# A change to a kernel

A Trainium2 kernel in raw Bass. Each change is traced through the code before it is run; then its result is given, and at the end why.

## The inputs

From the reference program:

~~~python
D_MODEL = 1024
BATCH = 1
SEQ = 256
DEPTH = 2
CHUNK = 64
EXPAND = 2
D_INNER = EXPAND * D_MODEL
POOL_WINDOWS = (2, 4, 8, 16)
N_POOL_GROUPS = len(POOL_WINDOWS)
POOL_GROUP = D_INNER // N_POOL_GROUPS
HGRN_HEAD_DIM = 128
HGRN_HEADS = D_INNER // HGRN_HEAD_DIM
N_MIXERS = 2
N_POOL_LAYERS = (DEPTH + 1) // 2
N_HGRN_LAYERS = DEPTH // 2
EPS = 1e-6
DEPTH_2 = 1
GRID_W = 64
CTX_LEN = 256
HEAD_DIM = 64
ATT_W = D_MODEL // 2
NA_HEADS = ATT_W // HEAD_DIM
NA_ROWS_MAX = 8
NA_COLS = 16
NA_QCOLS = 16
SG_W = D_MODEL // 4
SG_GROUPS = 4
SG_CHUNK = 128
CV_W = D_MODEL // 4
CV_GROUPS = 4
CV_KERNEL = 31
MIX_W = ATT_W + SG_W + CV_W
N_IN = 3 * ATT_W + 2 * SG_W + 2 * CV_W
D_FF = 256 * ((8 * D_MODEL // 3 + 255) // 256)
FFN_KERNEL = 3
NEG_INF = -1e30
_drawn_inputs = setup_inputs
def setup_inputs(seed=0):
    out = dict(first_inputs(seed))
    for name, value in second_inputs(seed + 1).items():
        if name != "x":
            out[name + "_2"] = value
    return out
def setup_inputs(seed=0):
    import zlib
    import numpy as np
    out = dict(_drawn_inputs(seed))
    spreads = {}
    factors = {'norm1_g_2': 5.311,
     'na_rpb_2': 8.0,
     'sg_norm_g_2': 8.0,
     'sg_norm_b_2': 24.314,
     'sg_b_2': 4.881,
     'cv_b_2': 64.0,
     'cv_norm_g_2': 57.764,
     'cv_norm_b_2': 180.524,
     'norm2_g_2': 3.556,
     'ffn_conv_b_2': 23.274}
    for name, (base, spread) in spreads.items():
        noise = np.random.default_rng([zlib.crc32(name.encode()), seed]).standard_normal(out[name].shape)
        drawn = base * np.exp(spread * noise) if base else spread * noise
        out[name] = __import__('jax').numpy.asarray(drawn.astype(out[name].dtype))
    for name, factor in factors.items():
        out[name] = (out[name] * factor).astype(out[name].dtype)
    return out
~~~

## The kernel

This version passes the check below. Parts that the changes do not touch are left out, as marked.

~~~python
from contextlib import ExitStack
import concourse.bass as bass
from concourse import mybir
P = 128
TOK = 256
D = 1024
KD = D // P
INNER = 2048
KI = INNER // P
HEADS = KI
ATT = 512
NA_HEADS = 8
# ... lines 13 to 34 left out
    def up(self, instruction, *key, by=1):
        instruction.then_inc(self.h, by)
        self.n += by
        if key:
            self.table[(self.name,) + key] = self.n
        return self.n
# ... lines 41 to 60 left out
class Unit:
    def __init__(self, parts, k0, c0):
        self.parts, self.k0, self.c0 = parts, k0, c0
        self.k, self.n = parts[0].shape[1], sum(p.shape[2] for p in parts)
        self.width = self.k * self.n
class Kernel:
# ... lines 67 to 71 left out
    def at(self, offset, name, shape, dt=F32):
        return self.nc.alloc_sbuf_tensor_at(name, [P] + shape, dt, offset=offset)
# ... lines 74 to 77 left out
        return (n * (1 if dt == U8 else 4) + 31) // 32 * 32
    def new(self, name, shape, dt=F32):
        t = self.at(self.top, name, shape, dt)
        self.top += self.size(shape, dt)
        assert self.top <= self.nc.sbuf_usable_end, (name, self.top)
        return t
    def memory(self):
        nc, new = self.nc, self.new
        self.top = (nc.sbuf_base + 63) // 64 * 64
        raw_at = self.top
        self.raw = [new(f"raw{j}", [UNIT]) for j in range(RAWS)]
        self.w_lo = [self.at(raw_at + j * UNIT * 4, f"w_lo{j}", [UNIT], F32R) for j in range(RAWS)]
# ... lines 90 to 97 stand in the diff
        self.sel = new("sel", [2, P])
        self.tables = [new(f"table{n}", [w]) for n, w in enumerate(self.TABLES)]
        self.s_pad = new("s_pad", [KD, 32])
        self.ada = new("ada", [3, 512])
        self.lb = new("lb", [4, KI])
        self.mask_diag = new("mask_diag", [P], U8)
        self.mask_level = new("mask_level", [7, 64], U8)
        self.rstd = new("rstd", [2, TOK])
        self.eps = new("eps", [2])
        self.nstat = new("nstat", [2, 8])
        self.stats = new("stats", [2, 8])
        self.soft = new("soft", [4, 4])
        self.hstat = new("hstat", [3, 2, 4])
        K, base = 1024, self.top
        def at(kb, name, shape, dt=F32):
            assert base + int(kb * K) + self.size(shape, dt) <= nc.sbuf_usable_end, name
            return self.at(base + int(kb * K), name, shape, dt)
# ... lines 115 to 163 left out
        self.QT = at(40, "QT", [4, TOK])
        self.WS = self.rstd[:, :, :].rearrange("p a (b q) -> p (a b) q", b=2)
        self.ada_raw += [at(74 + 8 * n, f"ada_raw{3 + n}", [UNIT]) for n in range(2)]
        self.EE = [self.at(x_at + 2 * n * K, f"EE{n}", [512]) for n in range(4)]
        self.PT = [self.at(x_at + (8 + 4 * n) * K, f"PT{n}", [4, TOK]) for n in range(2)]
        self.PT += [at(90 + 4 * n, f"PT{2 + n}", [4, TOK]) for n in range(2)]
        self.m_row = at(56, "m_row", [D])
        self.h_shift = at(60, "h_shift", [D])
        self.h_gain = at(64, "h_gain", [D])
        self.e_row = at(68, "e_row", [D])
        self.XN3 = at(16, "XN3", [2, D])
        self.last_row = at(24, "last_row", [D])
        self.GP = [at(28 + 2.25 * j, f"GP{j}", [2, TOK + 2]) for j in range(2)]
# ... lines 177 to 182 stand in the diff
        self.bias_dram = nc.dram_tensor("bias", (P, 2 * NA_HEADS * TOK), F32, kind="Internal").ap()
        bank = self.stack.enter_context
        self.acc = [bank(nc.psum_tensor(f"acc{b}", [P, 512], F32)) for b in range(4)]
        self.misc = [bank(nc.psum_tensor(f"misc{b}", [P, 512], F32)) for b in range(4)]
        def signal(name):
            return Signal(nc, self.stack, name, self.table)
        self.raw_in = [signal(f"raw_in{j}") for j in range(RAWS)]
        self.hi_done = signal("hi_done")
        self.lo_done = signal("lo_done")
        self.unit_over = signal("unit_over")
        self.tile_done = signal("tile_done")
        self.acc_free = [signal(f"acc_free{b}") for b in range(4)]
        self.V = signal("vector_step")
        self.A = signal("scalar_step")
# ... lines 197 to 200 left out
        self.gain_in = {n: signal(f"gain_in_{n}") for n in ("first", "out", "ctx", "final", "in2", "ffn", "end")}
# ... lines 202 to 212 left out
    def slabs(self):
# ... lines 214 to 219 left out
        self.unit, self.slab, self.tiles_of, self.last_of = [], [], {}, {}
        uses, t, turn = [0] * 4, 0, 0
        def slab(tiles, *units, banks=None):
            nonlocal t, turn
            u = len(self.slab)
            self.slab.append(list(range(len(self.unit), len(self.unit) + len(units))))
            self.unit += units
            self.tiles_of[u] = tiles_of(tiles, banks)
            return u
        def tiles_of(tiles, banks=None):
# ... lines 230 to 243 left out
        for g in range(4):
            slab(2, *by_k(pool_in, g * 512))
            slab(4, *by_column(pool_in, INNER + g * 512))
            grp = h["pool_w_grp"][0][g:g + 1].rearrange("a (k p) n -> p (a k) n", k=4)
            slab(4, *by_k(grp, 0))
        self.u_pool_out = slab(2, *by_k(pool_out, 0))
        slab(2, *by_k(pool_out, 512))
        self.u_query, self.u_forget, self.u_wide = [], [], []
        for p in range(PAIRS):
            if p == 0:
                values = by_k(hgrn_in, 2 * INNER)
                early = slab(0, values[0])
                self.u_query.append(slab(2, Unit([hgrn_in[:, :, 0:256]], 0, 0), banks=(0, 1)))
                self.u_forget.append(slab(2, Unit([hgrn_in[:, :, INNER:INNER + 256]], 0, 0), banks=(0, 1)))
                self.u_wide.append(slab(2, values[1], banks=(2, 3)))
                self.slab[self.u_wide[0]] = self.slab[early] + self.slab[self.u_wide[0]]
                turn = 0
            else:
                self.u_query.append(slab(2, *by_column(hgrn_in, p * 256, 256)))
                self.u_forget.append(slab(2, *by_column(hgrn_in, INNER + p * 256, 256)))
                self.u_wide.append(slab(2, *by_k(hgrn_in, (2 + p % 2) * INNER + p // 2 * 512)))
        out = [by_k(hgrn_out, c * 512) for c in range(2)]
        self.u_hgrn_out = slab(2, *out[0][0:3])
        slab(2, *out[1][0:3])
        for c in range(2):
            self.slab[self.u_hgrn_out + c] += self.slab[slab(0, out[c][3])]
        self.u_k = slab(8, *by_column(w_in2, 512))
        self.u_cv = slab(4, *by_column(w_in2, 2048))
        self.u_sg = slab(4, *by_column(w_in2, 1536))
        self.u_v = slab(4, *by_k(w_in2, 1024))
        self.u_q = slab(4, *by_column(w_in2, 0))
        self.s_banks, self.o_bank = [(turn + n) % 4 for n in (1, 2, 3)], turn % 4
        self.tiles_of["att"] = tiles_of(4, (self.o_bank,) * 4)
        self.u_out2 = slab(2, *by_k(w_out2, 0), banks=self.s_banks[0:2])
        slab(2, *by_k(w_out2, 512), banks=(self.s_banks[2], self.o_bank))
        self.u_up, self.u_down = [], []
        for i in range(12):
            if i < 11:
                self.u_up.append(slab(4, *[Unit([w_up[:, :, m * DFF + i * 256:m * DFF + i * 256 + 256]], 0, m * 256)
                                           for m in range(2)]))
            if i:
                self.u_down.append(slab(0, Unit([w_down[:, 2 * i - 2:2 * i, :]], 2 * i - 2, 0)))
        self.split = -1
    def first(self, u, n=0):
        return self.slab[u][n]
    def load(self, v):
        sp, s, j = self.nc.sync, self.unit[v], v % RAWS
# ... lines 291 to 297 left out
    def over(self, signal, v):
        self.table[("over", v)] = (signal.name, signal.n)
    def wait_over(self, eng, v):
        name, n = self.table.get(("over", v), ("tile_done", 1))
        eng.wait_ge((self.tile_done if name == "tile_done" else self.unit_over).h, n)
    def hi(self, v):
        if v >= len(self.unit):
            return
        act, j, w = self.nc.scalar, v % RAWS, self.unit[v].width
# ... lines 307 to 309 left out
        self.hi_done.up(act.activation(self.w_hi[v % RING][:, 0:w], self.raw[j][:, 0:w], ACT.Copy), v)
    def lo(self, v):
        if v >= len(self.unit):
            return
        dve, j, w = self.nc.vector, v % RAWS, self.unit[v].width
# ... lines 315 to 317 left out
    def unit_ready(self, v):
        if v > self.split:
            self.nc.tensor.wait_ge(self.lo_done.h, self.lo_done[v])
            self.split = v
    def weights(self, v):
        s = self.unit[v]
        return [w[:, 0:s.width].rearrange("p (k n) -> p k n", k=s.k)
                for w in (self.w_hi[v % RING], self.w_lo[v % RAWS])]
    def project(self, u, n, col, X, K, ready=None):
        pe, (xh, xl) = self.nc.tensor, X
        t, b, use = self.tiles_of[u][n]
        v = next(v for v in self.slab[u] if self.unit[v].c0 <= col < self.unit[v].c0 + self.unit[v].n)
        (wh, wl), c = self.weights(v), col - self.unit[v].c0
        self.unit_ready(v)
        if use:
            pe.wait_ge(self.acc_free[b].h, use)
        o = self.acc[b][:, 0:TOK]
        for k in range(K):
            if ready:
                ready(k)
# ... lines 338 to 343 stand in the diff
        pe, (xh, xl) = self.nc.tensor, X
        K = K or sum(self.unit[v].k for v in units)
        for v in units:
            s, (wh, wl) = self.unit[v], self.weights(v)
            first, last = s.k0 == 0, s.k0 + s.k == K
            self.unit_ready(v)
            for half, n in enumerate(tiles):
                t, b, use = self.tiles_of[u][n]
                if use and first:
                    pe.wait_ge(self.acc_free[b].h, use)
                o, ts, c = self.acc[b][:, 0:width], slice(half * P, half * P + P), col - s.c0
                for k in range(s.k):
                    if ready:
                        ready(half, s.k0 + k)
                    x, y = xh[:, s.k0 + k, ts], xl[:, s.k0 + k, ts]
                    end = last and k == s.k - 1
                    pe.matmul(o, x, wh[:, k, c:c + width], start=first and k == 0, stop=False)
                    pe.matmul(o, x, wl[:, k, c:c + width], start=False, stop=False)
                    m = pe.matmul(o, y, wh[:, k, c:c + width], start=False, stop=end)
                if last:
                    assert self.tile_done.up(m) == t
                    self.over(self.tile_done, v)
            if not last:
                self.unit_over.up(m)
                self.over(self.unit_over, v)
            if between:
                between(v)
    def complete(self, eng, u, n):
        t, b, _ = self.tiles_of[u][n]
        eng.wait_ge(self.tile_done.h, t)
        return b
    def freed(self, u, n, instruction):
        instruction.then_inc(self.acc_free[self.tiles_of[u][n][1]].h, 1)
    def wait_freed(self, eng, u, n):
        _, b, use = self.tiles_of[u][n]
        eng.wait_ge(self.acc_free[b].h, use + 1)
# ... lines 380 to 397 left out
        self.A.up(self.nc.scalar.activation(junk, src, ACT.Square, bias=0.0,
                                            accum_out=self.nstat[:, half, (c or 0):(c or 0) + 1]),
                  "square", name, half, c or 0)
    def dve_part(self, name, half):
        dve = self.nc.vector
        dve.wait_ge(self.A.h, self.A["square", name, half, 0])
        self.V.up(dve.tensor_scalar(self.nstat[:, half, 2:3], self.nstat[:, half, 0:1], 1.0 / D, EPS, ALU.mult,
                                    ALU.add), "part", name, half)
# ... lines 406 to 418 left out
    def dve_scale(self, name, half, src, dst, gain, shift=None, parts=2):
        dve, wide = self.nc.vector, D // parts
        for c in range(parts):
            f = slice(c * wide, c * wide + wide)
            n = self.V.up(dve.scalar_tensor_tensor(out=dst[:, half, f], in0=src[:, half, f],
                                                   scalar=self.nstat[:, half, 4:5], in1=gain[:, f],
                                                   op0=ALU.mult, op1=ALU.mult), "scaled", name, half, c)
            if shift is not None:
                dve.wait_ge(self.V.h, n)
                self.V.up(dve.tensor_tensor(dst[:, half, f], dst[:, half, f], shift[:, f], ALU.add),
# ... lines 429 to 444 left out
    def act_high(self, name, half, c, hi):
        act = self.nc.scalar
        act.wait_ge(self.T.h, self.T["turned", name, half, c])
        self.A.up(act.activation(hi[:, 4 * c:4 * c + 4, half * P:half * P + P], self.turned(name, half, c), ACT.Copy),
# ... lines 449 to 459 left out
    def both_ready(self, name):
        def wait(k):
            if k % 4 == 0:
                self.nc.tensor.wait_ge(self.V.h, self.V["xl", name, 1, k // 4])
        return wait
# ... lines 465 to 489 left out
    def pool_start(self):
# ... lines 491 to 494 left out
        G.up(pool.affine_select(out=ident[:, :], in_=ident[:, :], compare_op=ALU.not_equal, fill=1.0,
                                base=0, pattern=[[-1, P]], channel_multiplier=1), "ident")
# ... lines 497 to 499 left out
        for n in range(4):
            w = 2 << n
            for c0, c1 in ((0, 256), (256, 384)):
                bb = band[:, n, c0:c1]
                pool.wait_ge(G.h, m)
                t = G.up(pool.affine_select(out=bb, in_=bb, compare_op=ALU.is_ge, fill=0.0, base=0,
                                            pattern=[[1, c1 - c0]], channel_multiplier=-1))
                pool.wait_ge(G.h, t)
                G.up(pool.affine_select(out=bb, in_=bb, compare_op=ALU.is_ge, fill=0.0, base=w - 1,
                                        pattern=[[-1, c1 - c0]], channel_multiplier=1), "band")
# ... lines 510 to 525 left out
    def dve_start(self):
        dve, V = self.nc.vector, self.V
# ... lines 528 to 539 left out
        self.dve_low("x", 0, 0, self.XH, self.XL)
        self.dve_low("x", 0, 1, self.XH, self.XL)
        self.lo(0)
        self.dve_low("x", 1, 0, self.XH, self.XL)
        self.dve_low("x", 1, 1, self.XH, self.XL)
# ... lines 545 to 550 left out
        for n in range(4):
            f = V.up(dve.tensor_scalar(self.first_of[:, n, :], self.iota_i[:, :], float(2 << n), 0.5 ** (n + 1),
                                       ALU.min, ALU.mult))
# ... lines 554 to 557 left out
        f = V.up(dve.tensor_tensor(self.band[:, :, 0:16], self.band[:, :, 0:16], self.first_of[:, :, :], ALU.mult))
# ... lines 559 to 574 left out
    def dve_bounds(self):
        dve, V, lb = self.nc.vector, self.V, self.lb
        dve.wait_ge(self.A.h, self.A["bounds"])
        t = V.up(dve.tensor_tensor(lb[:, 2, :], lb[:, 0, :], lb[:, 1, :], ALU.add))
# ... lines 579 to 581 left out
        V.up(dve.tensor_tensor(lb[:, 3, :], lb[:, 0, :], lb[:, 2, :], ALU.mult))
        t = V.up(dve.tensor_tensor(lb[:, 1, :], lb[:, 1, :], lb[:, 2, :], ALU.mult))
        dve.wait_ge(V.h, t)
        t = V.up(dve.tensor_tensor(lb[:, 0, :], lb[:, 3, :], lb[:, 1, :], ALU.add))
# ... lines 586 to 588 left out
        V.up(dve.tensor_scalar(lb[:, 1, :], lb[:, 0, :], -1.0, 1.0, ALU.mult, ALU.add), "lb")
    def act_start(self):
        act, A = self.nc.scalar, self.A
# ... lines 592 to 597 left out
        self.act_high("x", 0, 0, self.XH)
        self.act_high("x", 0, 1, self.XH)
        self.hi(0)
        self.act_high("x", 1, 0, self.XH)
        self.act_high("x", 1, 1, self.XH)
# ... lines 603 to 646 left out
    def dve_ada(self, g):
# ... lines 648 to 650 left out
        self.V.up(dve.tensor_tensor(self.ada[:, g, :], self.misc[1][:, :], self.ada[:, g, :], ALU.add),
# ... lines 652 to 689 left out
    def pool_bias(self):
# ... lines 691 to 698 left out
        for a in range(2):
            for r in range(2):
                u = 4 + 4 * a + 2 * r
                pool.wait_ge(self.tile_done.h, self.tiles_of[u][0][0])
# ... lines 703 to 707 left out
                pool.wait_ge(self.tile_done.h, self.tiles_of[u + 1][0][0])
# ... lines 709 to 714 left out
    def pe_pool(self):
        pe, X = self.nc.tensor, (self.XH, self.XL)
        for g in range(4):
            u = 3 * g
            self.project_tokens(u, (0, 1), self.slab[u], 0, 512, X, self.half_ready("x") if g == 0 else None,
                                self.pe_between)
            for n in range(4):
                self.project(u + 1, n, n * P, X, KD)
# ... lines 723 to 739 left out
            for n in range(4):
                self.project(u + 2, n, n * P, (self.p_hi, self.p_lo), 4)
            self.pe_between(self.first(u + 2))
    def act_pool(self):
        act = self.nc.scalar
        for g in range(4):
# ... lines 746 to 749 left out
            for half in range(2):
                b = self.complete(act, u, half)
                self.freed(u, half, act.activation(self.v_tok[:, half, :], self.acc[b][:, :], ACT.Copy))
            self.hi(self.first(u, 1) + RING)
            for n in range(2):
                act.wait_ge(self.T.h, self.T["pooled", g, n])
                pt = self.misc[2 + n][:, :].rearrange("p (k t) -> p k t", k=2)
                if g:
                    act.wait_ge(self.tile_done.h, self.tiles_of[u - 1][3][0])
                self.A.up(act.activation(self.p_hi[:, 2 * n:2 * n + 2, :], pt, ACT.Copy), "p_hi", g, n)
            if g:
                act.wait_ge(self.V.h, self.V["m_lo", 4 * g - 1])
            for n in range(4):
                b = self.complete(act, u + 1, n)
                self.freed(u + 1, n, act.activation(self.sg[:, n, :], self.acc[b][:, 0:TOK], ACT.Silu, bias=0.0))
# ... lines 765 to 769 left out
            for n in range(4):
                self.wait_freed(act, u + 2, n)
                self.A.up(act.activation(self.MH[:, 4 * g + n, :], self.sg[:, n, :], ACT.Copy), "m_hi", 4 * g + n)
# ... lines 773 to 777 left out
        dve, V = self.nc.vector, self.V
# ... lines 779 to 900 left out
        dve, V, AT, misc = self.nc.vector, self.V, self.AT[h], self.misc
# ... lines 902 to 938 left out
        act, A = self.nc.scalar, self.A
# ... lines 940 to 953 left out
        dve, V = self.nc.vector, self.V
# ... lines 955 to 998 left out
        dve, V, QK, DD = self.nc.vector, self.V, self.QK[p % 2], self.DD
# ... lines 1000 to 1019 left out
    def pe_hgrn(self):
        X = (self.XH, self.XL)
# ... lines 1022 to 1048 left out
    def act_hgrn(self):
        act, A, acc = self.nc.scalar, self.A, self.acc
# ... lines 1051 to 1101 left out
        dve, V = self.nc.vector, self.V
# ... lines 1103 to 1246 left out
    def dve_out1(self):
# ... lines 1248 to 1278 left out
        dve.wait_ge(self.tile_done.h, self.tiles_of[u0 + 1][1][0])
# ... lines 1280 to 1282 left out
        for half in range(2):
            for c in range(2):
                self.dve_low("in2", half, c, self.XH, self.XL)
        self.lo(self.first(u0, 3) + RING)
        self.lo(self.first(u0 + 1, 3) + RING)
    def sp_second(self):
        sp, h = self.nc.sync, self.h
        sp.wait_ge(self.tile_done.h, self.tiles_of[self.u_hgrn_out + 1][1][0])
# ... lines 1291 to 1304 left out
        self.sp_stream(self.first(self.u_k) + 8, self.first(self.u_up[0]) + 1)
        for a in range(KD + 6, 3 * KD):
            self.ada_load(a)
        sp.wait_ge(self.tile_done.h, self.tiles_of["att"][3][0])
        self.gain_in["ffn"].up(sp.dma_start(self.h_gain[:, :], self.spread("norm2_g_2", 0, D, P)), "all", by=16)
        self.sp_stream(self.first(self.u_up[0]) + 1, self.first(self.u_up[0]) + 4)
        self.gain_in["end"].up(sp.dma_start(self.last_row[:, :], self.spread("final_norm_g_2", 0, D, P)), "all", by=16)
        self.sp_stream(self.first(self.u_up[0]) + 4, len(self.unit))
    def pe_in2(self):
        pe, X, HC = self.nc.tensor, (self.XH, self.XL), (self.HCH, self.HCL)
        k, cv, sg, v, q = self.u_k, self.u_cv, self.u_sg, self.u_v, self.u_q
        for n in range(4):
            self.project(k, n, n * P, HC, KD)
# ... lines 1318 to 1321 left out
        for n in range(4):
            self.project(k, 4 + n, n * P, X, KD, self.both_ready("in2") if n == 0 else None)
        for n in range(4):
            self.project(cv, n, n * P, X, KD)
# ... lines 1326 to 1329 left out
        for n in range(2):
            self.project(sg, n, n * P, X, KD)
        self.project_tokens(sg, (2, 3), self.slab[sg][1:], 256, 256, X)
        self.project_tokens(v, (0, 1), self.slab[v], 0, 512, X)
        self.project_tokens(v, (2, 3), self.slab[v], 0, 512, HC)
# ... lines 1335 to 1342 left out
        for n in range(4):
            self.project(q, n, n * P, X, KD)
    def act_in2(self):
        act, A, acc = self.nc.scalar, self.A, self.acc
        k, cv, sg, v, q = self.u_k, self.u_cv, self.u_sg, self.u_v, self.u_q
        for n in range(4, 8):
            b = self.complete(act, k, n)
            self.freed(k, n, act.activation(self.KT[:, n - 4, 0:TOK], acc[b][:, 0:TOK], ACT.Copy))
            if n in (5, 7):
                self.hi(self.first(k, n // 2 - 2) + RING)
        for f in range(2):
            b = self.complete(act, cv, 2 + f)
            self.freed(cv, 2 + f, act.activation(self.CA[:, f, :], acc[b][:, 0:TOK], ACT.Sigmoid, bias=0.0))
        for f in range(2):
            self.hi(self.first(cv, f) + RING)
        for n in range(2):
            b = self.complete(act, sg, n)
            self.freed(sg, n, act.activation(self.U[:, n, :], acc[b][:, 0:TOK], ACT.Gelu_apprx_tanh, bias=0.0))
        self.hi(self.first(sg, 0) + RING)
        for n in range(2):
            b = self.complete(act, sg, 2 + n)
            self.freed(sg, 2 + n, act.activation(self.VG[:, n, :], acc[b][:, 0:TOK], ACT.Gelu_apprx_tanh, bias=0.0))
# ... lines 1365 to 1369 left out
        for n in range(4):
            b = self.complete(act, v, n)
            self.freed(v, n, act.activation(self.VV[:, n, :], acc[b][:, :], ACT.Copy))
        for n in range(2):
            self.hi(self.first(v, n) + RING)
        for n in range(4):
            b = self.complete(act, q, n)
            self.freed(q, n, act.activation(self.QT[:, n, :], acc[b][:, 0:TOK], ACT.Copy, scale=0.125))
            if n == 1:
                act.wait_ge(self.V.h, self.V["gated2"])
                A.up(act.activation(self.MIXH[:, 4:6, :], self.U[:, :, :], ACT.Copy), "mix_gate")
                self.hi(self.first(q, 0) + RING)
        self.hi(self.first(q, 1) + RING)
    def conv_taps(self, k0, k1):
        dve, V, u = self.nc.vector, self.V, self.u_cv
        for k in range(k0, k1):
            for f in range(2):
                w, x = self.param("cv_w_2", 2 * k + f), self.CP[:, f, k:k + TOK]
                if k == 0:
                    self.wait_freed(dve, u, f)
                    V.up(dve.tensor_scalar(self.CA[:, f, :], x, w, self.param("cv_b_2", f), ALU.mult, ALU.add),
                         "tap", k, f)
                else:
                    dve.wait_ge(V.h, V["tap", k - 1, f])
                    V.up(dve.scalar_tensor_tensor(out=self.CA[:, f, :], in0=x, scalar=w, in1=self.CA[:, f, :],
                                                  op0=ALU.mult, op1=ALU.add), "tap", k, f)
    def dve_in2(self):
        dve, V, acc = self.nc.vector, self.V, self.acc
# ... lines 1398 to 1402 left out
        for f in range(2):
            self.wait_freed(dve, cv, 2 + f)
            dve.wait_ge(V.h, z)
            b = self.complete(dve, cv, f)
            self.freed(cv, f, dve.tensor_tensor(self.CP[:, f, 15:15 + TOK], acc[b][:, 0:TOK], self.CA[:, f, :],
                                                ALU.mult))
# ... lines 1409 to 1415 left out
        for n in range(2):
# ... lines 1417 to 1422 left out
            V.up(dve.tensor_scalar(st[:, n, 0:1], st[:, n, 7:8], EPS, None, ALU.add), "var", n)
        for n in range(2):
# ... lines 1425 to 1428 left out
            t = V.up(dve.tensor_scalar(VG, VG, st[:, n, 6:7], st[:, n, 2:3], ALU.subtract, ALU.mult))
            dve.wait_ge(V.h, t)
            t = V.up(dve.tensor_tensor(VG, VG, self.SR[:, 0, :], ALU.mult))
            dve.wait_ge(V.h, t)
            V.up(dve.tensor_tensor(VG, VG, self.SR[:, 1, :], ALU.add), "vg", n)
# ... lines 1434 to 1440 left out
        t = V.up(dve.tensor_tensor(mv, mv, view(self.BS, 0, (P, 2), (0, 2), (1, P)), ALU.add))
        dve.wait_ge(V.h, t)
        V.up(dve.tensor_tensor(uv, uv, mv, ALU.mult), "gated2")
# ... lines 1444 to 1451 left out
    def score_bank(self, s, e):
        banks = [self.misc[0]] + [self.acc[b] for b in self.s_banks]
# ... lines 1454 to 1472 left out
    def pe_values(self, j):
        pe = self.nc.tensor
        t, b, use = self.tiles_of["att"][j]
        pe.wait_ge(self.A.h, self.A["turned", 2 * j + 1, 1])
        pe.wait_ge(self.acc_free[b].h, use)
        if j == 0:
            pe.wait_ge(self.V.h, self.V["cv_var"])
        for k in range(4):
            for e in range(2):
                m = pe.matmul(self.acc[b][64 * e:64 * e + 64, 0:TOK],
                              self.VV[:, k, (2 * j + e) * 64:(2 * j + e) * 64 + 64], self.PT[j % 2 * 2 + e][:, k, :],
                              start=k == 0, stop=k == 3)
        assert self.tile_done.up(m, "att", j) == t
    def pe_group_sum(self, name, src):
        self.T.up(self.nc.tensor.matmul(self.acc[self.o_bank][:, :], self.block64[:, :], src, start=True, stop=True),
# ... lines 1488 to 1520 left out
    def act_turned(self, s):
        act, j, h = self.nc.scalar, s // 2, s % 2
        act.wait_ge(self.T.h, self.T["e_read", s])
        if j > 1 and h == 0:
            act.wait_ge(self.tile_done.h, self.tiles_of["att"][j - 2][0])
        for e in range(2):
            self.A.up(act.activation(self.PT[j % 2 * 2 + e][:, :, h * P:h * P + P],
                                     self.misc[2 + e][:, :].rearrange("p (k t) -> p k t", k=4), ACT.Copy),
                      "turned", s, e)
    def act_finish(self, j):
        act, (t, b, _) = self.nc.scalar, self.tiles_of["att"][j]
        act.wait_ge(self.tile_done.h, t)
        self.A.up(act.activation(self.MIXH[:, j, :], self.acc[b][:, 0:TOK], ACT.Copy), "mix", j)
    def act_attention(self):
        act, A = self.nc.scalar, self.A
# ... lines 1536 to 1548 left out
        A.up(act.activation(rsf, rsf, ACT.Sqrt, bias=self.eps[:, 0:1], scale=1.0 / 64), "cv_root")
# ... lines 1550 to 1553 left out
        A.up(act.activation(self.MIXH[:, 6:8, :], self.CA[:, :, :], ACT.Copy), "mix_conv")
    def dve_softmax(self, s):
        dve, V, j, h = self.nc.vector, self.V, s // 2, s % 2
        dve.wait_ge(self.T.h, self.T["scores", s])
        for e in range(2):
            bias = view(self.BIAS, (h * NA_HEADS + 2 * j + e) * TOK + TOK - 1, (-1, TOK))
            S, n = self.score_bank(s, e), s % 2 * 2 + e
            t = V.up(dve.tensor_tensor(S[:, 0:TOK], S[:, 0:TOK], bias, ALU.add))
            dve.wait_ge(V.h, t)
            V.up(dve.tensor_reduce(self.soft[:, n, 0:1], S[:, :], AX_X, ALU.max, negate=True), "max", s, e)
    def dve_normalize(self, s):
        dve, V = self.nc.vector, self.V
        for e in range(2):
# ... lines 1567 to 1570 left out
            V.up(dve.tensor_scalar(self.EE[n][:, :], self.EE[n][:, :], self.soft[:, n, 2:3], None, ALU.mult), "p", s, e)
    def dve_finish(self, j):
        dve, (t, b, use) = self.nc.vector, self.tiles_of["att"][j]
        dve.wait_ge(self.A.h, self.A["mix", j])
        dve.tensor_tensor(self.MIXL[:, j, :], self.acc[b][:, 0:TOK], self.MIXH[:, j, :].bitcast(F32),
                          ALU.subtract).then_inc(self.acc_free[b].h, 1)
    def dve_attention(self):
        dve, V, v = self.nc.vector, self.V, self.first(self.u_out2)
# ... lines 1579 to 1582 left out
        for s in range(self.STEPS):
# ... lines 1584 to 1586 left out
            if s == 1:
                dve.wait_ge(self.T.h, self.T["group", "mean"])
                V.up(dve.scalar_tensor_tensor(out=caf, in0=self.acc[self.o_bank][:, :], scalar=-1.0 / 64, in1=caf,
                                              op0=ALU.mult, op1=ALU.add), "cv_mean")
                self.dve_ada(1)
            if s == 2:
                dve.wait_ge(self.T.h, self.T["group", "square"])
                V.up(dve.tensor_copy(rsf, self.acc[self.o_bank][:, :]), "cv_var")
# ... lines 1595 to 1602 left out
        t = V.up(dve.tensor_tensor(caf, caf, rsf, ALU.mult))
        dve.wait_ge(V.h, t)
        for f in range(2):
            V.up(dve.tensor_scalar(self.CA[:, f, :], self.CA[:, f, :], self.param("cv_norm_g_2", f),
                                   self.param("cv_norm_b_2", f), ALU.mult, ALU.add), "cv_scaled")
# ... lines 1608 to 1611 left out
    def pe_out2_part(self, c, ks):
        pe, u = self.nc.tensor, self.u_out2 + c
        for half in range(2):
            t, b, use = self.tiles_of[u][half]
            o, ts = self.acc[b][:, :], slice(half * P, half * P + P)
            if ks[0] == 4:
                pe.wait_ge(self.acc_free[b].h, use)
            for k in ks:
                v = self.first(u, k // 4)
                (wh, wl), x, y = self.weights(v), self.MIXH[:, k, ts], self.MIXL[:, k, ts]
                self.unit_ready(v)
                if c == 0 and half == 0:
                    self.mix_ready(k)
                pe.matmul(o, x, wh[:, k % 4, :], start=k == 4, stop=False)
                pe.matmul(o, x, wl[:, k % 4, :], start=False, stop=False)
                m = pe.matmul(o, y, wh[:, k % 4, :], start=False, stop=k == 7)
                if k == 3 and half == 1:
                    self.unit_over.up(m)
                    self.over(self.unit_over, v)
            if ks[-1] == 7:
                assert self.tile_done.up(m) == t
                self.over(self.tile_done, self.first(u, 1))
    def mix_ready(self, k):
        pe = self.nc.tensor
        if k < 4:
            _, b, use = self.tiles_of["att"][k]
            pe.wait_ge(self.acc_free[b].h, use + 1)
        else:
            pe.wait_ge(self.V.h, self.V["mix_gate" if k < 6 else "mix_conv"])
    def pe_out2(self):
# ... lines 1642 to 1652 left out
        pe.wait_ge(self.A.h, self.A["shift", "ffn"])
        self.pe_rows("ffn_gain", 2, 0, range(4), range(4))
        self.pe_out2_part(1, (3, 6, 7))
        for half in range(2):
            for c in range(2):
                self.pe_turn("ffn", half, c, self.XN3)
    def act_out2(self):
        act, u0 = self.nc.scalar, self.u_out2
        act.wait_ge(self.tile_done.h, self.tiles_of["att"][3][0])
        act.wait_ge(self.T.h, self.T["rows", "mix"])
        for c in range(2):
            self.A.up(act.activation(self.m_row[:, c * 512:c * 512 + 512], self.misc[c][:, :], ACT.Copy), "m_row")
        for c in range(2):
            self.A.up(act.activation(self.h_shift[:, c * 512:c * 512 + 512], self.misc[2 + c][:, :], ACT.Copy),
                      "shift", "ffn")
        self.hi(self.first(u0, 0) + RING)
        for half in range(2):
            act.wait_ge(self.V.h, self.V["added", u0, half])
            self.act_square("ffn", half, self.x_tok[:, half, 0:512], self.XN3[:, half, 0:512], 0)
        self.hi(self.first(u0, 1) + RING)
        act.wait_ge(self.T.h, self.T["rows", "ffn_gain"])
        for c in range(2):
            self.A.up(act.activation(self.e_row[:, c * 512:c * 512 + 512], self.misc[2 + c][:, :], ACT.Copy), "e_row")
        self.A.up(act.activation(self.eps[:, 1:2], self.eps[:, 0:1], ACT.Sqrt, bias=0.0))
        for half in range(2):
            act.wait_ge(self.V.h, self.V["added", u0 + 1, half])
            self.act_square("ffn", half, self.x_tok[:, half, 512:D], self.XN3[:, half, 512:D], 1)
            self.act_root("ffn", half, 2)
        for half in range(2):
            for c in range(2):
                self.act_high("ffn", half, c, self.XH)
        self.hi(self.first(u0 + 1, 0) + RING)
        self.hi(self.first(u0 + 1, 1) + RING)
    def add_scaled(self, u, half, c):
        dve, V, f = self.nc.vector, self.V, slice(c * 512, c * 512 + 512)
        b = self.complete(dve, u, half)
        ins = dve.tensor_tensor(self.Y[:, half, f], self.acc[b][:, :], self.m_row[:, f], ALU.mult)
        self.freed(u, half, ins)
        self.wait_freed(dve, u, half)
        V.up(dve.tensor_tensor(self.x_tok[:, half, f], self.Y[:, half, f], self.x_tok[:, half, f], ALU.add),
             "added", u, half)
    def dve_out2(self):
        dve, V, u0 = self.nc.vector, self.V, self.u_out2
        self.lo(self.first(u0, 0) + RING)
        for j in range(2):
            V.up(dve.memset(self.GP[j][:, :, :], 0.0), "gp")
        dve.wait_ge(self.A.h, self.A["m_row"])
        for half in range(2):
            self.add_scaled(u0, half, 0)
            self.dve_part("ffn", half)
        self.dve_gain_rows("ffn", self.h_gain, 0)
        for half in range(2):
            self.add_scaled(u0 + 1, half, 1)
        for half in range(2):
            self.dve_root("ffn", half)
            self.dve_scale("ffn", half, self.x_tok, self.XN3, self.h_gain, self.h_shift)
        for half in range(2):
            for c in range(2):
                self.dve_low("ffn", half, c, self.XH, self.XL)
        for n in (1, 2, 3):
# ... lines 1713 to 1720 stand in the diff
        self.unit_ready(v)
        pe.wait_ge(self.V.h, self.V["f_lo", i])
        for half in range(2):
            ts = slice(half * P, half * P + P)
            for c in range(2):
                o, f = self.misc[2 * half + c][:, :], slice(c * 512, c * 512 + 512)
                for k in range(2):
                    pe.matmul(o, xh[:, k, ts], wh[:, k, f], start=i == 0 and k == 0, stop=False)
                    pe.matmul(o, xh[:, k, ts], wl[:, k, f], start=False, stop=False)
                    m = pe.matmul(o, xl[:, k, ts], wh[:, k, f], start=False, stop=i == 10 and k == 1)
                if i == 10:
                    self.T.up(m, "down", half, c)
        if i < 10:
            self.unit_over.up(m, "down", i)
            self.over(self.unit_over, v)
    def pe_ffn(self):
        self.pe_up(0)
        for i in range(1, 11):
            self.pe_up(i)
            self.pe_down(i - 1)
        self.pe_down(10)
    def act_ffn(self):
        act, A, acc = self.nc.scalar, self.A, self.acc
        act.wait_ge(self.V.h, self.V["gp"])
        for i in range(11):
            u, GP, GC = self.u_up[i], self.GP[i % 2], self.GC[i % 2]
            for f in range(2):
# ... lines 1748 to 1761 stand in the diff
            if i:
                self.hi(self.first(self.u_down[i - 1]) + RING)
    def dve_ffn(self):
        dve, V, acc = self.nc.vector, self.V, self.acc
        for i in range(11):
            u, GP, GC = self.u_up[i], self.GP[i % 2], self.GC[i % 2]
            if i > 1:
                dve.wait_ge(V.h, V["f_lo", i - 2])
            for tap in range(3):
                for f in range(2):
# ... lines 1772 to 1777 stand in the diff
                    else:
                        dve.wait_ge(V.h, V["ffn_tap", i, tap - 1, f])
                        V.up(dve.scalar_tensor_tensor(out=GC[:, f, :], in0=GP[:, f, tap:tap + TOK], scalar=w,
                                                      in1=GC[:, f, :], op0=ALU.mult, op1=ALU.add),
# ... lines 1782 to 1790 stand in the diff
                                   ALU.subtract), "f_lo", i)
            if i:
                self.lo(self.first(self.u_down[i - 1]) + RING)
    def act_end(self):
        act = self.nc.scalar
        self.A.up(act.activation(self.eps[:, 1:2], self.eps[:, 0:1], ACT.Sqrt, bias=0.0))
        for half in range(2):
            for c in range(2):
                act.wait_ge(self.V.h, self.V["last", half, c])
                self.act_square("end", half, self.x_tok[:, half, c * 512:c * 512 + 512], self.XN3[:, half, c * 512:c * 512 + 512], c)
            self.act_root("end", half, 2)
    def dve_end(self):
        dve, V = self.nc.vector, self.V
        dve.wait_ge(self.gain_in["end"].h, self.gain_in["end"]["all"])
        for half in range(2):
            for c in range(2):
                f = slice(c * 512, c * 512 + 512)
                dve.wait_ge(self.T.h, self.T["down", half, c])
                t = V.up(dve.tensor_tensor(self.Y[:, half, f], self.misc[2 * half + c][:, :], self.e_row[:, f], ALU.mult))
                dve.wait_ge(V.h, t)
                V.up(dve.tensor_tensor(self.x_tok[:, half, f], self.Y[:, half, f], self.x_tok[:, half, f], ALU.add),
# ... lines 1812 to 1895 left out
~~~

## The check

Each version is built for the chip and then run in the instruction-level simulator with its race detector on. The run must end, and the outputs must be finite and agree with the reference within bounds. A version can fail by a data race, a semaphore race, a deadlock, NaN or inf, wrong values, a read of memory that it has not written, or a refusal by the build. The simulator fills memory that was never written with NaN and refuses most reads of bytes that still belong to an earlier tile.

## Change 1, to the kernel above

~~~diff
--- before.py
+++ after.py
@@ -90,8 +90,8 @@
         self.w_hi = [new(f"w_hi{j}", [UNIT], F32R) for j in range(RING)]
         self.x_tok = new("x_tok", [2, D])
         x_at = self.top
-        self.XH = new("XH", [KD, TOK], F32R)
-        self.XL = new("XL", [KD, TOK], F32R)
+        self.X2 = new("X2", [2, KD, TOK], F32R)
+        self.XH, self.XL = self.X2[:, 0], self.X2[:, 1]
         self.ident = new("ident", [P])
         self.ones = new("ones", [P])
         self.block64 = new("block64", [P])
@@ -177,6 +177,7 @@
         self.GC = [at(33 + 2 * j, f"GC{j}", [2, TOK]) for j in range(2)]
         self.FH = [at(37 + 2 * j, f"FH{j}", [2, TOK], F32R) for j in range(2)]
         self.FL = [at(41 + 2 * j, f"FL{j}", [2, TOK], F32R) for j in range(2)]
+        self.UU = [at(56 + 2 * j, f"UU{j}", [2, TOK]) for j in range(2)]
         self.Y = at(46, "Y", [2, D])
         self.OT = at(16, "OT", [2, D])
         self.scratch = nc.dram_tensor("rpb_padded", (NA_HEADS * 15, P), F32, kind="Internal").ap()
@@ -338,6 +339,26 @@
             pe.matmul(o, wh[:, k, c:c + P], xh[:, k, :], start=k == 0, stop=False)
             pe.matmul(o, wh[:, k, c:c + P], xl[:, k, :], start=False, stop=False)
             m = pe.matmul(o, wl[:, k, c:c + P], xh[:, k, :], start=False, stop=k == K - 1)
+        assert self.tile_done.up(m) == t
+        self.over(self.tile_done, v)
+    def project_wide(self, u, n, col, ready=None):
+        pe, (t, b, use) = self.nc.tensor, self.tiles_of[u][n]
+        v = next(v for v in self.slab[u] if self.unit[v].c0 <= col < self.unit[v].c0 + self.unit[v].n)
+        (wh, wl), c = self.weights(v), col - self.unit[v].c0
+        self.unit_ready(v)
+        if use:
+            pe.wait_ge(self.acc_free[b].h, use)
+        o, low = self.acc[b][:, :].rearrange("p (a t) -> p a t", a=2), self.acc[b][:, 0:TOK]
+        for k in range(KD):
+            if ready:
+                ready(k)
+            both = self.X2[:, :, k, :]
+            if k < KD - 1:
+                pe.matmul(o, wh[:, k, c:c + P], both, start=k == 0, stop=False)
+                pe.matmul(low, wl[:, k, c:c + P], self.XH[:, k, :], start=False, stop=False)
+            else:
+                pe.matmul(low, wl[:, k, c:c + P], self.XH[:, k, :], start=False, stop=False)
+                m = pe.matmul(o, wh[:, k, c:c + P], both, start=False, stop=True)
         assert self.tile_done.up(m) == t
         self.over(self.tile_done, v)
     def project_tokens(self, u, tiles, units, col, width, X, ready=None, between=None, K=None):
@@ -1713,8 +1734,7 @@
             self.lo(self.first(u0) + n + RING)
     def pe_up(self, i):
         for n in range(4):
-            self.project(self.u_up[i], n, n * P, (self.XH, self.XL), KD,
-                         self.both_ready("ffn") if i == 0 and n == 0 else None)
+            self.project_wide(self.u_up[i], n, n * P, self.both_ready("ffn") if i == 0 and n == 0 else None)
     def pe_down(self, i):
         pe, v = self.nc.tensor, self.first(self.u_down[i])
         (wh, wl), xh, xl = self.weights(v), self.FH[i % 2], self.FL[i % 2]
@@ -1748,14 +1768,18 @@
                 b = self.complete(act, u, f)
                 if i > 1:
                     act.wait_ge(self.V.h, self.V["ffn_tap", i - 2, 2, f])
-                self.freed(u, f, act.activation(GP[:, f, 1:1 + TOK], acc[b][:, 0:TOK], ACT.Copy))
+                A.up(act.activation(GP[:, f, 1:1 + TOK], acc[b][:, 0:TOK], ACT.Copy), "gp", i, f)
             self.hi(self.first(u, 0) + RING)
             for f in range(2):
                 act.wait_ge(self.V.h, self.V["ffn_tap", i, 2, f])
                 A.up(act.activation(GC[:, f, :], GC[:, f, :], ACT.Silu, bias=0.0), "ffn_silu", i, f)
             self.hi(self.first(u, 1) + RING)
             for f in range(2):
-                self.wait_freed(act, u, 2 + f)
+                b = self.complete(act, u, 2 + f)
+                if i > 1:
+                    act.wait_ge(self.V.h, self.V["ffn_rest", i - 2, f])
+                A.up(act.activation(self.UU[i % 2][:, f, :], acc[b][:, TOK:2 * TOK], ACT.Copy), "rest", i, f)
+            act.wait_ge(self.V.h, self.V["ffn_rest", i, 1])
             if i > 1:
                 act.wait_ge(self.unit_over.h, self.unit_over["down", i - 2])
             A.up(act.activation(self.FH[i % 2][:, :, :], GC[:, :, :], ACT.Copy), "f_hi", i)
@@ -1772,6 +1796,9 @@
                     k = 2 * i + f
                     w = self.param("ffn_conv_w_2", KF * tap + k)
                     if tap == 0:
+                        dve.wait_ge(self.A.h, self.A["gp", i, f])
+                        gp = GP[:, f, 1:1 + TOK]
+                        self.freed(u, f, dve.tensor_tensor(gp, gp, acc[self.tiles_of[u][f][1]][:, TOK:2 * TOK], ALU.add))
                         self.wait_freed(dve, u, f)
                         V.up(dve.tensor_scalar(GC[:, f, :], GP[:, f, 0:TOK], w, self.param("ffn_conv_b_2", k),
                                                ALU.mult, ALU.add), "ffn_tap", i, tap, f)
@@ -1782,9 +1809,12 @@
                              "ffn_tap", i, tap, f)
             self.lo(self.first(u, 0) + RING)
             for f in range(2):
+                dve.wait_ge(self.A.h, self.A["rest", i, f])
+                uu = self.UU[i % 2][:, f, :]
+                self.freed(u, 2 + f, dve.tensor_tensor(uu, uu, acc[self.tiles_of[u][2 + f][1]][:, 0:TOK], ALU.add))
+                self.wait_freed(dve, u, 2 + f)
                 dve.wait_ge(self.A.h, self.A["ffn_silu", i, f])
-                b = self.complete(dve, u, 2 + f)
-                self.freed(u, 2 + f, dve.tensor_tensor(GC[:, f, :], GC[:, f, :], acc[b][:, 0:TOK], ALU.mult))
+                V.up(dve.tensor_tensor(GC[:, f, :], GC[:, f, :], uu, ALU.mult), "ffn_rest", i, f)
             self.lo(self.first(u, 1) + RING)
             dve.wait_ge(self.A.h, self.A["f_hi", i])
             V.up(dve.tensor_tensor(self.FL[i % 2][:, :, :], GC[:, :, :], self.FH[i % 2][:, :, :].bitcast(F32),
~~~

### Trace

**Step 1. The hunks.**
- Hunk 1: `XH` and `XL` become the two halves of one tensor `X2` `[2, KD, TOK]` F32R.
- Hunk 2: `UU[0]` and `UU[1]`, each `[2, TOK]` F32, are placed at 56 and 58 KiB.
- Hunk 3: `project_wide` writes all 512 columns of one `acc` bank, with a high-weight product against both input halves and a low-weight product into columns 0:256.
- Hunk 4: `pe_up` calls it for its four tiles.
- Hunk 5 (ACT): tiles 0 and 1 are copied to `GP` and signal `A["gp", i, f]` instead of `acc_free`. Tiles 2 and 3 copy columns 256:512 into `UU`, signal `A["rest", i, f]`, and ACT waits `V["ffn_rest", i, 1]` before `f_hi`.
- Hunk 6 (DVE): tap 0 first adds columns 256:512 into `GP` and frees the bank.
- Hunk 7 (DVE): columns 0:256 are added into `UU`, the bank is freed, and `GC` is multiplied by `UU`, signalling `ffn_rest`.

**Step 2. Layout of X2.** Old `XH` and `XL` took 8·256·4 = 8192 bytes each, back to back. `X2` takes 16384 bytes, with half 0 at `x_at` and half 1 at `x_at` + 8 KiB. The overlays `EE` (`x_at` + 0..8 KiB) and `PT[0:2]` (`x_at` + 8..16 KiB) meet the same bytes as before, and `self.top` does not move. Printed users slice with three indices, for instance `hi[:, 4 * c:4 * c + 4, ...]`, which suits the three remaining dimensions. Uses of `XH` in unprinted lines cannot be checked.

**Step 3. Does the wide product compute the right sum?** With k = 0, `both = self.X2[:, :, 0, :]` has shape [128, 2, 256] and steps 2048 and 1 elements, staying within a partition. The output is [128, 2, 256] over one bank, 512 fp32, which is the PSUM and moving limit. Columns 0:256 gather wh·xh and 256:512 gather wh·xl. The `low` matmul adds wl·xh to 0:256. Adding the two halves gives wh·xh + wh·xl + wl·xh, the same three terms as `project`.

**Step 4. Do the accumulation flags hold?** At k = 0 the wide matmul is first with `start=True`; it clears the bank's bits and overwrites all 512 columns, so the bits are set everywhere. The `low` matmul that follows has `start=False` and accumulates. A middle trip, k = 4, adds wide and then low. At k = 7 the order turns: low first, then the wide matmul with `stop=True`, covering the entire bank. No column is left unclosed, and `m` is the last matmul. The Trainium skill's TensorE page says matmuls complete in program order, so `tile_done` on `m` covers the low product too, and `over` may release both weight slots.

**Step 5. Are the inputs ready at k = 0?** The first matmul now reads `XL` at once. `both_ready` waits `V["xl", "ffn", 1, 0]` at k = 0 and `V["xl", "ffn", 1, 1]` at k = 4. `dve_out2` runs the half 0 calls of `dve_low` before half 1, so the first count also covers half 0, c = 0. Later tiles follow on the same queue. Closed for both halves of `X2`.

**Step 6. UU's bytes.** Each `UU` is 2048 bytes, so together they cover 56 to 60 KiB, exactly `m_row`. Is `m_row` still wanted? Its last printed read is `add_scaled(u0 + 1, 1, 1)`. That multiply increments `acc_free`; DVE passes `wait_freed` before the next `V` increment, then issues `dve_scale` and `dve_low`. PE waits on their `xl` counts, raises `tile_done`, and ACT waits for tile 2 before writing `UU[0]`. For i = 1 the same chain holds for `UU[1]`. `dve_end` uses `e_row` at 68, `Y` ends at 54, and `h_shift` starts at 60. No printed tensor of this phase overlaps.

**Step 7. GP, by iteration.** At i = 0, ACT waits `tile_done`, copies 0:256 of the bank to `GP[0][:, f, 1:257]` and raises `A["gp", 0, f]`. DVE waits that, adds the other half in place and increments `acc_free`; `self.wait_freed(dve, u, f)` then holds tap 0 until the add completes. The vector page warns that same-engine read-after-write needs a semaphore; this line provides it. Columns 0 and 257 come from the memset, ordered by `V["gp"]` through ACT. At i = 2, and at i = 10 likewise, ACT waits tap 2 of i - 2 before reusing the buffer. The tap 1 and tap 2 reads wait on the preceding `ffn_tap`, later than the in-place add.

**Step 8. Can the two engines collide in a bank?** ACT's read ends before `A["gp", i, f]` or `A["rest", i, f]` rises, and DVE reads the same bank only after that. PE rewrites it only after `acc_free` reaches `use`, incremented by the DVE add. Each add has one PSUM input and one SBUF input, which is legal, and its output is in SBUF.

**Step 9. acc_free counts.** Each tile still gives one increment: tiles 0 and 1 now by DVE rather than ACT, tiles 2 and 3 by DVE as before. Count `use + 1` can be reached only by this tile's own add, since the bank's next tile cannot start before it. No stale increment can meet the wait.

**Step 10. UU and GC.** DVE adds to `uu`, waits `wait_freed(dve, u, 2 + f)`, then waits `ffn_silu`, then multiplies. Both operands are complete. Reuse at i = 2 waits `V["ffn_rest", 0, f]`, after the multiply's read. ACT's removed `wait_freed` protected `f_hi` from an unfinished `GC`; its replacement `V["ffn_rest", i, 1]` covers f = 1 and, being a later count on in-order DVE, f = 0. `FL` then waits `f_hi`, which follows that wait.

**Step 11. Is there a cycle?** ACT at trip i: gp 0, gp 1, hi, silu 0 and 1 (needing taps), hi, rest 0 and 1, wait `ffn_rest` i, f_hi. DVE: taps (needing gp), lo, add (needing rest 0), multiply (needing silu), add (rest 1), multiply, lo, f_lo. Both rest copies need only tiles 2 and 3 and `ffn_rest` of i - 2, never an item of trip i behind DVE's wait. `self.hi(self.first(u, 1) + RING)` needs tile 3 finished at most, whose bank DVE freed at trip i - 1. DVE's `lo` after the taps finds its `hi` issued before silu. PE at i = 10 runs `pe_up(10)`, then `pe_down(9)` on f_lo 9, then `pe_down(10)`; none of these closes a loop. The wait lines inside `hi` and `lo` are unprinted.

**Step 12. New names.** ACT and DVE already consulted each other's table in both directions (`ffn_tap` and `ffn_silu`), and `.get(("over", v), ...)` allows for absent entries. The keys `("gp", i, f)` on A and `("gp",)` on V differ by signal name and do not clash.

**Step 13. Weighing.** No fault follows from the printed lines. The riskiest new access is the `UU` write over `m_row`, closed by the `both_ready("ffn")` wait followed by `self.complete(act, u, 2 + f)`. Next is the in-place `GP` add, closed by `self.wait_freed(dve, u, f)`. What remains is unprinted uses of `XH` as a tensor handle. The forecast is that the version will pass.

Verdict before the run: it passes the check (chance of passing: 88 in 100).

### Result

The version passed the check. It also gave the right result on a Trainium2 chip.

## Why change 1 passed

A near version read memory that it had not written, or went out of bounds:

~~~text
RuntimeError: Attempt to read data for sbuf tensor X2_66 (id: 23) accessed memory that's potentially conflicting with
  - XH_64 (line 73, 
~~~

From that version to this one:

~~~diff
--- before.py
+++ after.py
@@ -91,7 +91,6 @@
         self.x_tok = new("x_tok", [2, D])
         x_at = self.top
-        self.XH = new("XH", [KD, TOK], F32R)
-        self.XL = new("XL", [KD, TOK], F32R)
-        self.X2 = self.at(x_at, "X2", [2, KD, TOK], F32R)
+        self.X2 = new("X2", [2, KD, TOK], F32R)
+        self.XH, self.XL = self.X2[:, 0], self.X2[:, 1]
         self.ident = new("ident", [P])
         self.ones = new("ones", [P])
~~~

The easiest place to break is the operand of the wide matmul, `both = self.X2[:, :, k, :]`, which takes high and low activations in one access. Its bytes are written through `XH` and `XL`, by calls such as `self.act_high("ffn", half, c, self.XH)` and `self.dve_low("ffn", half, c, self.XH, self.XL)`.

The line that keeps it right is `self.XH, self.XL = self.X2[:, 0], self.X2[:, 1]`. Writer and reader then name one tensor, allocated once by `new`.

The near version had the same bytes, 2 × 8192 from `x_at`, but three tensors: `XH`, `XL`, and `X2` laid over them with `self.at(x_at, ...)`. Its message says a read of `X2_66` touched memory potentially conflicting with `XH_64`. The text is cut off and names no instruction; the reader is likely a wide matmul of `project_wide`. The rule, that most reads of bytes written as one tensor are refused when made as another, comes from the check's text and the message, not from a skill page. The addresses agree, so the near version's fault looks like one of ownership only; its chip behaviour is not run.

The sum also holds: the first wide matmul overwrites all 512 columns, the `low` products add to 0:256, and DVE later adds the two halves: the `TOK:2 * TOK` half into `GP` for tiles 0 and 1, and the `0:TOK` half into `UU` for tiles 2 and 3.

The trace in hindsight. Step 2 came closest to the deciding point, with "`XH` and `XL` become the two halves of one tensor" from step 1 behind it, but it checked only bytes and slicing. It never asked under which tensor the bytes are written and read, which is what the near run turns on. Steps 3 and 4 close the sum and the flags, and steps 7 to 10 close the handovers between ACT and DVE. Step 5 and the ordering in step 6 rest partly on the body of `dve_low`, and step 11 on waits inside `hi` and `lo`, all left out. The pass settles, for this run, the doubt about unprinted uses of `XH` as a handle, and the chip run gave the right values.

To carry over. When a change makes one operand span two formerly separate buffers, check that the writers use views of the same allocation as the reader; matching addresses alone do not satisfy this simulator.
